# A change to a kernel

A Trainium2 kernel in Tile. Each change is traced through the code before it is run; then its result is given, and at the end why.

## The inputs

From the reference program:

~~~python
D_MODEL = 1024
BATCH = 1
SEQ = 256
DEPTH = 2
N_MIXERS = 2
N_HEADS = 16
HEAD_DIM = D_MODEL // N_HEADS
MOBA_BLOCK = 256
MOBA_TOPK = 3
Q_CHUNK = 32
ROPE_THETA = 10000.0
CONV_WIDTH = 3
D_FF = 2816
RMS_EPS = 1e-6
NEG_INF = -1e30
N_CONV_LAYERS = (DEPTH + 1) // 2
N_ATTN_LAYERS = DEPTH // 2
kernel_name = "hybrid_shortconv_moba_convffn"
_drawn_inputs = setup_inputs
def setup_inputs(seed: int = 0) -> dict:
    key = jax.random.key(seed)
    ks = jax.random.split(key, 16)
    D = D_MODEL
    f32 = jnp.float32
    def nrm(k, shape, scale):
        return jax.random.normal(k, shape, dtype=f32) * scale
    return {
        "x": nrm(ks[0], (BATCH, SEQ, D), 1.0),
        "mix_norm": 1.0 + nrm(ks[1], (DEPTH, D), 0.02),
        "sc_w_in": nrm(ks[2], (N_CONV_LAYERS, D, 3 * D), D ** -0.5),
        "sc_w_conv": nrm(ks[3], (N_CONV_LAYERS, CONV_WIDTH, D), CONV_WIDTH ** -0.5),
        "sc_w_out": nrm(ks[4], (N_CONV_LAYERS, D, D), D ** -0.5),
        "moba_w_qkv": nrm(ks[5], (N_ATTN_LAYERS, D, 3 * D), D ** -0.5),
        "moba_w_o": nrm(ks[6], (N_ATTN_LAYERS, D, D), D ** -0.5),
        "ffn_norm": 1.0 + nrm(ks[7], (DEPTH, D), 0.02),
        "ffn_w_up": nrm(ks[8], (DEPTH, D, 2 * D_FF), D ** -0.5),
        "ffn_w_conv": nrm(ks[9], (DEPTH, CONV_WIDTH, 2 * D_FF), CONV_WIDTH ** -0.5),
        "ffn_w_down": nrm(ks[10], (DEPTH, D_FF, D), D_FF ** -0.5),
        "final_norm": 1.0 + nrm(ks[11], (D,), 0.02),
    }
def setup_inputs(seed=0):
    import zlib
    import numpy as np
    out = dict(_drawn_inputs(seed))
    spreads = {}
    factors = {'ffn_norm': 3.469, 'final_norm': 2.827}
    for name, (base, spread) in spreads.items():
        noise = np.random.default_rng([zlib.crc32(name.encode()), seed]).standard_normal(out[name].shape)
        drawn = base * np.exp(spread * noise) if base else spread * noise
        out[name] = __import__('jax').numpy.asarray(drawn.astype(out[name].dtype))
    for name, factor in factors.items():
        out[name] = (out[name] * factor).astype(out[name].dtype)
    return out
~~~

## The kernel

This version passes the check below.

~~~python
from contextlib import ExitStack
from functools import partial
import numpy as np
import concourse.bass as bass
import concourse.tile as tile
from concourse import mybir
from concourse._compat import with_exitstack
F32 = mybir.dt.float32
F32R = mybir.dt.float32r
AF = mybir.ActivationFunctionType
ALU = mybir.AluOpType
P = 128
D = 1024
T = 256
DFF = 2816
NH = 16
HD = 64
ND = D // P
NF = DFF // P
EPS = 1e-6
NEG = -1e30
U = 1024
LAG_MIX = 3
LAG_FFN = 4
NG = 4
GROUPS = 4
LOADS = 4
SPLITS = 6
NBIG = 14
NT = 10
LINE = 128
INPUTS_AT = {0: 0, "out": 0, 1: 0, "down0": 0, 2: 0, "o": 0, 3: 0, "down1": 0}
NPS = 7
def in_turn(w):
    return w.reshape(*w.shape[:-1], -1, 2).swapaxes(-1, -2).reshape(w.shape)
WARM = 7
FIRST = [(0, ((0, 0),)), (0, ((0, 1), (0, 2)))]
FIRST += [(k, tuple((j, i) for i in range(3))) for k, j in ((0, 1), (1, 0), (1, 1))]
FIRST += [(k, tuple((j, i) for j in range(2) for i in range(3))) for k in range(2, ND)]
def weight_plan():
    plan = [("first", n) for n in range(len(FIRST))]
    for j in range(ND):
        if j > 1:
            plan += [("in", 0, 1, j), ("in", 0, 2, j), ("in", 0, 0, j)]
        if j >= LAG_MIX:
            plan.append(("out", 0, j - LAG_MIX))
    plan += [("out", 0, j) for j in range(ND - LAG_MIX, ND)]
    for layer in range(2):
        if layer == 1:
            for g in range(GROUPS):
                plan += [(n, g, half) for n in "qk" for half in range(2)]
                if g in (0, GROUPS - 1):
                    plan += [("v", g // 2, c) for c in range(4)]
            plan += [("o", m) for m in range(ND)]
        for j in range(NF):
            plan += [("up", layer, 0, j), ("up", layer, 1, j)]
            if j >= LAG_FFN:
                plan.append(("down", layer, j - LAG_FFN))
        plan += [("down", layer, j) for j in range(NF - LAG_FFN, NF)]
    return plan
PLAN = weight_plan()
INDEX = {k: i for i, k in enumerate(PLAN)}
NU = len(PLAN)
def weights_at(u, part):
    n = PLAN[u]
    if n[0] == "v" or n[:2] == ("down", 1):
        return 64
    if n[0] == "up" and n[1] == 1 and n[3] > LAG_FFN:
        return 16 if part == "lo" else 48
    second = {"first": n[1] % 2, "in": n[2:3] == (2,), "out": True, "down": False, "up": n[2:3] == (1,)}
    return 16 if second.get(n[0], n[-1] % 2) else 48
WIDTH = [P * len(FIRST[k[1]][1]) if k[0] == "first" else U for k in PLAN]
CHUNKS = [[0, 1, 2, 3, 4], [5, 6], [7, 8], [9, 10]]
while CHUNKS[-1][-1] + 1 < NU:
    _s = CHUNKS[-1][-1] + 1
    CHUNKS.append(list(range(_s, min(_s + 2, NU))))
CHUNK_OF = {u: (c, sum(WIDTH[v] for v in us if v < u)) for c, us in enumerate(CHUNKS) for u in us}
CHUNK_WIDTH = [sum(WIDTH[u] for u in us) for us in CHUNKS]
CHUNK_START = [P * sum(CHUNK_WIDTH[:c]) for c in range(len(CHUNKS))]
class InOrder:
    def __init__(self, tc, engine):
        self.tc, self.engine, self.last = tc, engine, None
    def __getattr__(self, name):
        f = getattr(self.engine, name)
        def call(*args, **kw):
            r = f(*args, **kw)
            if self.last is not None:
                self.tc.add_manual_dep(
                    r.ins,
                    self.last.name,
                    mybir.DependencyInfo(
                        mybir.DependencyClass.NoSync, mybir.DependencyReason.DATA
                    ),
                    reason="issue order",
                )
            self.last = r.ins
            return r
        return call
@with_exitstack
def trunk(ctx: ExitStack, tc: tile.TileContext, x, wall, small, ropes, masks, final, out):
    nc = tc.nc
    V, S, G, E, Q = (
        InOrder(tc, e) for e in (nc.vector, nc.scalar, nc.gpsimd, nc.tensor, nc.sync)
    )
    cp = ctx.enter_context(tc.tile_pool(name="cp", bufs=1))
    wp = ctx.enter_context(tc.tile_pool(name="wp", bufs=LOADS))
    ap_ = ctx.enter_context(tc.tile_pool(name="act", bufs=2))
    pp = ctx.enter_context(tc.tile_pool(name="pp", bufs=4, space=bass.MemoryType.PSUM))
    head = cp.tile([P, NG * ND + 2 * T], F32, name="head")
    gn_c = head[:, : NG * ND]
    xt = [head[:, NG * ND :].rearrange("p (a t) -> p a t", a=2)]
    xt += [cp.tile([P, 2, T], F32, name=f"xt{i}") for i in range(1, 4)]
    sm = cp.tile([P, 3 * ND + 2 * 3 * 2 * NF], F32, name="sm")
    rope = cp.tile([P, 3, T], F32, name="rope")
    mk = cp.tile([P, P + T], F32, name="mk")
    ones = cp.tile([P, P], F32, name="ones")
    eps = cp.tile([P, 80], F32, name="eps")[:, 0:1]
    ones_r = cp.tile([P, P + 80], F32R, name="ones_r")[:, :P]
    def line(pool, w, off=0, dtype=F32, **kw):
        return pool.tile([P, -(-(off + w) // LINE) * LINE], dtype, **kw)[:, off : off + w]
    class Turned:
        def __init__(self, places):
            self.columns = places.rearrange("p a i -> p i a")
            self.places = places
    def by_place(v):
        return v.rearrange("p (i a) -> p a i", a=2)
    def turned(**kw):
        return Turned(ap_.tile([P, T], F32R, **kw).rearrange("p (a i) -> p a i", a=2))
    def gain(i, m):
        return gn_c[:, i * ND + m : i * ND + m + 1]
    def mix_tap(t, j):
        o = t * ND + j
        return sm[:, o : o + 1]
    def ffn_tap(layer, t, half, j):
        o = 3 * ND + ((layer * 3 + t) * 2 + half) * NF + j
        return sm[:, o : o + 1]
    state = {"dma": 0, "split": 0}
    raw, hi, lo = {}, {}, {}
    def load_chunk(queue=None):
        c = state["dma"]
        state["dma"] += 1
        w = CHUNK_WIDTH[c]
        raw[c] = wp.tile([P, w], F32, name=f"raw{c}", tag="raw", bufs=LOADS)
        if queue is None:
            load_part(Q, c, 0, w)
    def load_part(queue, c, a, b):
        s = CHUNK_START[c]
        src = wall[s : s + P * CHUNK_WIDTH[c]].rearrange("(p f) -> p f", p=P)
        queue.dma_start(raw[c][:, a:b], src[:, a:b])
    def load_unit(queue, u):
        c, o = CHUNK_OF[u]
        load_part(queue, c, o, o + WIDTH[u])
    def load_x(queue, *ks):
        o = NG * ND
        a, b = o + ks[0] * T if ks[0] else 0, o + (ks[-1] + 1) * T
        if ks[-1] < 2:
            dst = head[:, a:b]
        else:
            dst = xt[ks[0] // 2][:, ks[0] % 2 : ks[-1] % 2 + 1, :].rearrange("p a t -> p (a t)")
        queue.dma_start(dst, x[:, a:b])
    def split_next(later=False):
        u = state["split"]
        if u >= NU:
            return
        state["split"] += 1
        c, o = CHUNK_OF[u]
        while state["dma"] <= min(c + LOADS - 1, len(CHUNKS) - 1):
            load_chunk()
        w = WIDTH[u]
        src = raw[c][:, o : o + w]
        at = {n: weights_at(u, n) for n in ("hi", "lo")}
        hi[u], lo[u] = (
            line(wp, U + 127 - at[n], at[n], F32R, name=f"{n}{u}", tag=n, bufs=SPLITS)[:, :w]
            for n in ("hi", "lo")
        )
        if u < 2:
            V.tensor_copy(hi[u], src)
            V.tensor_sub(lo[u], src, hi[u].bitcast(F32))
            if u == 0:
                scaled(0, (0,), nm0)
            return
        S.activation(hi[u], src, AF.Copy)
        low = partial(V.tensor_sub, lo[u], src, hi[u].bitcast(F32))
        if later:
            return low
        low()
    def unit(key):
        u = INDEX[key]
        while state["split"] <= u:
            split_next()
        return hi[u], lo[u]
    tasks = []
    def spawn(*gens):
        tasks.extend(gens)
    def slot(splits=1, ahead=True):
        for _ in range(splits if ahead else 0):
            split_next()
        def place(g):
            return g.__name__ != "gathered", (g.__name__ == "rotate") == ahead
        for g in sorted(tasks, key=place):
            if next(g, StopIteration) is StopIteration:
                tasks.remove(g)
        for _ in range(0 if ahead else splits):
            split_next()
    def bank(name, tag="b"):
        return pp.tile([P, 2, T], F32, name=name, tag=tag, bufs=4)
    class Norm:
        def __init__(self):
            self.xh, self.xl, self.sq, self.total = [None] * ND, [None] * ND, [], None
            self.plain, self.both = [None] * ND, [None] * ND
    def xslice(m):
        return xt[m // 2][:, m % 2, :]
    def square(i, pair, nm):
        nm.sq.append(pair_tile(f"sq{i}_{pair}"))
        S.activation(nm.sq[-1], xt[pair], AF.Square)
    def sum_squares(i, nm, early=False):
        if early:
            a = nm.sq[0]
            for pair in range(1, 4):
                V.tensor_add(a, a, nm.sq[pair])
                yield
        else:
            a, b, c, d = nm.sq
            V.tensor_add(a, a, b)
            V.tensor_add(c, c, d)
            yield
            V.tensor_add(a, a, c)
        total = half_tile(f"total{i}")
        V.tensor_add(total, a[:, 0, :], a[:, 1, :])
        nm.total = [
            ap_.tile([P, T], F32R, name=f"total{c}{i}", tag=f"total{c}", bufs=1) for c in "hl"
        ]
        V.tensor_copy(nm.total[0], total)
        V.tensor_sub(nm.total[1], total, nm.total[0].bitcast(F32))
    def scaled(i, ms, nm):
        for m in ms:
            tile_ = ap_.tile([P, 2 * T], F32R, name=f"x{i}_{m}", tag=f"x{m}", bufs=1)
            if i == 2:
                x_ = xslice(m).rearrange("p (a i) -> p a i", a=2)
                parts = tile_.rearrange("p (c a i) -> p c a i", c=2, a=2)
                nm.plain[m] = tuple(tile_[:, c * T : (c + 1) * T] for c in range(2))
            else:
                x_ = by_place(xslice(m))
                parts = tile_.rearrange("p (a c i) -> p c a i", c=2, a=2)
                nm.both[m] = tile_.rearrange("p (a i) -> p i a", a=2)
            xh, xl = (Turned(parts[:, c]) for c in range(2))
            h, l = xh.places, xl.places
            S.activation(h, x_, AF.Copy, scale=gain(i, m))
            V.scalar_tensor_tensor(
                l, x_, gain(i, m), h.bitcast(F32), op0=ALU.mult, op1=ALU.subtract
            )
            nm.xh[m], nm.xl[m] = xh.columns, xl.columns
    def prep(i, pair, nm, splits=2):
        scaled(i, (2 * pair, 2 * pair + 1), nm)
        if pair:
            square(i, pair - 1, nm)
        if pair == 3:
            square(i, pair, nm)
            sums = sum_squares(i, nm)
            next(sums)
            for _ in range(splits):
                split_next()
            next(sums, None)
    def table(func):
        t = line(ap_, 1, name="table", tag="table", bufs=1)
        S.activation(t, ones[:, 0:1], func)
    def finish_norm(i, nm, squared=False, tag="b"):
        ps = bank(f"ss{i}", tag=tag)
        for part, total in enumerate(nm.total):
            E.matmul(
                ps[:, 0, :], ones_r, total, start=part == 0, stop=part == 1, skip_group_check=True
            )
        rms = line(ap_, T, name=f"rms{i}", tag="rms", bufs=1)
        S.activation(rms, ps[:, 0, :], AF.Sqrt, bias=eps, scale=1.0 / D)
        nm.r = line(ap_, T, name=f"rstd{i}", tag="rstd", bufs=2)
        V.reciprocal(nm.r, rms)
        if squared:
            nm.r2 = ap_.tile([P, T], F32, name=f"rstd2{i}", tag="rstd2", bufs=1)
            V.tensor_mul(nm.r2, nm.r, nm.r)
    def by_token(nm):
        nm.rc = line(ap_, 2, name="rc", tag="rc", bufs=1)
        diagonal = half_tile("diagonal")
        for t in range(2):
            V.tensor_tensor_reduce(
                diagonal[:, :P], nm.r[:, t * P : (t + 1) * P], ident,
                op0=ALU.mult, op1=ALU.add, scale=1.0, scalar=0.0, accum_out=nm.rc[:, t : t + 1],
            )
    def passes(dst, w, a, start, stop):
        wh, wl = w
        ah, al = a
        kw = {"skip_group_check": True}
        E.matmul(dst, wh, ah, start=start, stop=False, **kw)
        E.matmul(dst, wh, al, start=False, stop=False, **kw)
        E.matmul(dst, wl, ah, start=False, stop=stop, **kw)
    def project(dst, w, nm, ks=range(ND), start=True):
        wh, wl = w
        for k in ks:
            s = slice(k * P, (k + 1) * P)
            passes(
                dst, (wh[:, s], wl[:, s]), (nm.xh[k], nm.xl[k]), start=start and k == 0, stop=k == ND - 1
            )
    def project_both(dst, w, nm, ks=range(ND)):
        wh, wl = w
        kw = {"skip_group_check": True}
        for k in ks:
            s = slice(k * P, (k + 1) * P)
            E.matmul(
                dst.rearrange("p c t -> p (c t)"), wh[:, s], nm.both[k], start=k == 0, stop=False, **kw
            )
            E.matmul(dst[:, 0, :], wl[:, s], nm.xh[k], start=False, stop=k == ND - 1, **kw)
    class Accum:
        def __init__(self, name):
            self.b = [bank(f"{name}{i}", tag="a") for i in range(4)]
        def add(self, key, a, first, last, ms=range(ND)):
            wh, wl = unit(key)
            for m in ms:
                s = slice(m * P, (m + 1) * P)
                passes(
                    self.b[m // 2][:, m % 2, :],
                    (wh[:, s], wl[:, s]),
                    a,
                    start=first and m % 2 == 0,
                    stop=last,
                )
        def finish(self, keys, parts, then):
            for pair in range(4):
                for m in (2 * pair, 2 * pair + 1):
                    for n, (key, a) in enumerate(zip(keys, parts)):
                        self.add(key, a, False, n == len(keys) - 1, [m])
                V.tensor_add(xt[pair], xt[pair], self.b[pair])
                if pair:
                    then(pair - 1)
            then(3)
    class TokenAccum:
        def __init__(self, name):
            self.b = [
                [bank(f"{name}{t}{h}").rearrange("p a t -> p (a t)") for h in range(2)]
                for t in range(2)
            ]
        def seed(self, t, h, x):
            S.activation(self.b[t][h], x, AF.Copy)
        def add(self, key, a, first, last, ts=range(2), cols=((0, 512), (512, D))):
            wh, wl = (w.rearrange("p (h a i) -> p h i a", h=2, a=2) for w in unit(key))
            kw = {"skip_group_check": True}
            for t in ts:
                ah, al = (v[:, t * P : (t + 1) * P] for v in a)
                for c0, c1 in cols:
                    s = (slice(None), c0 // 512, slice(c0 % 512 // 2, (c0 % 512 + c1 - c0) // 2))
                    if c0 == self.CUT:
                        dst = self.end
                    else:
                        dst = self.b[t][c0 // 512][:, c0 % 512 : c0 % 512 + c1 - c0]
                    E.matmul(dst, ah, wh[s], start=False, stop=False, **kw)
                    E.matmul(dst, al, wh[s], start=False, stop=False, **kw)
                    E.matmul(dst, ah, wl[s], start=False, stop=last, **kw)
        CUT = 768
        def finish(self, keys, parts, then):
            self.end = bank("end", tag="a")[:, 0, :]
            S.activation(self.end, self.b[1][1][:, self.CUT - 512 :], AF.Copy)
            both, last = ((0, 512), (512, D)), len(keys) - 1
            norm = self.norm(0, self.b[0], (0, 512, D))
            for n, (key, a) in enumerate(zip(keys, parts)):
                for cols in both:
                    self.add(key, a, False, n == last, [0], [cols])
                    if n == last:
                        next(norm)
            cuts = (0, 512, self.CUT, D)
            b = (self.b[1][0], self.b[1][1][:, : self.CUT - 512], self.end)
            norm = self.norm(1, b, cuts)
            for cols in zip(cuts, cuts[1:]):
                for n, (key, a) in enumerate(zip(keys, parts)):
                    self.add(key, a, False, n == last, [1], [cols])
                next(norm)
        def norm(self, t, b, cuts):
            ss, rms, r = (
                ap_.tile([P, 4], F32, name=f"{n}4_{t}", tag=f"{n}4", bufs=2)
                for n in ("ss", "rms", "r")
            )
            of = [pair_tile(f"of{t}{h}").rearrange("p a t -> p (a t)") for h in range(2)]
            of = [of[c // 512][:, c % 512 : c % 512 + e - c] for c, e in zip(cuts, cuts[1:])]
            gains = [gain_row[:, c:e] for c, e in zip(cuts, cuts[1:])]
            sq = pair_tile(f"sq4_{t}").rearrange("p a t -> p (a t)")
            last = len(b) - 1
            for n, v in enumerate(b):
                square = sq[:, : cuts[n + 1] - cuts[n]]
                S.activation(square, v, AF.Square, scale=D**-0.5, accum_out=ss[:, n : n + 1])
                if n == last:
                    break
                V.tensor_mul(of[n], v, gains[n])
                so_far = ss[:, n : n + 1]
                V.tensor_scalar(
                    ss[:, 3:4], so_far, EPS if n == 0 else ss[:, 3:4], None, op0=ALU.add
                )
                yield
            S.activation(rms[:, 0:1], ss[:, last : last + 1], AF.Sqrt, bias=ss[:, 3:4])
            V.reciprocal(r[:, 0:1], rms[:, 0:1])
            rows = out[t * P : (t + 1) * P]
            S.activation(of[0], of[0], AF.Copy, scale=r[:, 0:1])
            V.scalar_tensor_tensor(
                of[last], b[last], r[:, 0:1], gains[last], op0=ALU.mult, op1=ALU.mult
            )
            (S if t else Q).dma_start(rows[:, 0:512], of[0])
            Q.dma_start(rows[:, cuts[last] : D], of[last])
            if last == 2:
                V.tensor_scalar(of[1], of[1], r[:, 0:1], None, op0=ALU.mult)
                Q.dma_start(rows[:, cuts[1] : cuts[2]], of[1])
            yield
    def split_act(h, l, v):
        S.activation(h, v, AF.Copy)
        V.tensor_sub(l, v, h.bitcast(F32))
    def half_tile(name):
        return ap_.tile([P, T], F32, name=name, tag="t", bufs=NT)
    def pair_tile(name):
        return ap_.tile([P, 2, T], F32, name=name, tag="big", bufs=NBIG)
    def split_turned(name, v):
        h, l = (turned(name=name + c, tag="ps" + c, bufs=NPS) for c in "hl")
        split_act(h.places, l.places, by_place(v))
        return h.columns, l.columns
    def split_tiles(name, kind):
        return tuple(
            line(ap_, T, INPUTS_AT[kind], F32R, name=name + c, tag="ps" + c, bufs=NPS) for c in "hl"
        )
    def taps(*parts):
        for y, src, w in parts:
            S.activation(y, src, AF.Copy, scale=w(2))
        for t in (1, 0):
            o = 2 - t
            for y, src, w in parts:
                V.scalar_tensor_tensor(
                    y[:, o:], src[:, : T - o], w(t), y[:, o:], op0=ALU.mult, op1=ALU.add
                )
    V.memset(ones, 1.0)
    V.memset(eps, EPS)
    V.tensor_copy(ones_r, ones)
    for _ in range(4):
        load_chunk("by unit")
    load_unit(Q, 0)
    load_x(S, 0)
    load_unit(S, 1)
    load_unit(Q, 2)
    load_x(Q, 1)
    load_unit(Q, 3)
    load_unit(Q, 4)
    load_x(Q, 2)
    load_unit(Q, 5)
    load_x(Q, 3)
    load_unit(Q, 6)
    load_x(Q, 4, 5)
    load_unit(Q, 7)
    load_unit(Q, 8)
    load_x(Q, 6, 7)
    load_unit(Q, 9)
    load_unit(Q, 10)
    Q.dma_start(sm, small)
    ident = mk[:, 0:P]
    causal1 = mk[:, P : P + T]
    causal0 = causal1[:, P:T]
    table(AF.Sqrt)
    nm0 = nm = Norm()
    busy = bank("busy", tag="a")
    for _ in range(WARM):
        E.matmul(busy[:, 0, :P], ones, ones, start=True, stop=True)
    ys = {}
    def mix_cv(j, cv_ps, out_y):
        cn, cv, y = (half_tile(f"{n}{j}") for n in ("cn", "cv", "y"))
        V.tensor_mul(cn, cv_ps[:, 0, :], nm0.r2)
        V.tensor_mul(cv, cv_ps[:, 1, :], cn)
        yield
        taps((y, cv, lambda t: mix_tap(t, j)))
        G.tensor_mul(y, y, nm0.r)
        out_y.append(y)
    def mix_b(j, b_ps, in_y, wait=1):
        for _ in range(wait):
            yield
        yb = half_tile(f"yb{j}")
        V.tensor_mul(yb, b_ps[:, 0, :], in_y[0])
        yield
        ys[j] = split_turned(f"ys{j}", yb)
    firsts = [(bank(f"cv{j}", tag="a"), bank(f"b{j}", tag="a")) for j in range(2)]
    sums = sum_squares(0, nm, True)
    for n, (k, cols) in enumerate(FIRST):
        if k and cols[0] == (0, 0):
            scaled(0, (k,), nm)
            unit(("first", n))
            if k % 2 == 0:
                square(0, k // 2 - 1, nm)
            if k in (5, 7):
                next(sums)
        wh, wl = unit(("first", n))
        three = [(wh, nm.xh[k]), (wh, nm.xl[k]), (wl, nm.xh[k])]
        for w, x_ in three if n else three[::2] + three[1:2]:
            for c, (j, i) in enumerate(cols):
                E.matmul(
                    firsts[j][i // 2][:, i % 2, :],
                    w[:, c * P : (c + 1) * P],
                    x_,
                    start=k == 0 and w is wh and x_ is nm.xh[k] and i != 1,
                    stop=k == 7 and w is wl,
                    skip_group_check=True,
                )
    square(0, 3, nm)
    for _ in sums:
        pass
    for _ in range(3):
        split_next()
    finish_norm(0, nm, squared=True)
    for j, (cv_ps, b_ps) in enumerate(firsts):
        box = []
        spawn(mix_cv(j, cv_ps, box), mix_b(j, b_ps, box, 2 + j))
    for j in range(2, ND):
        cv_ps, b_ps, box = bank(f"cv{j}"), bank(f"b{j}"), []
        project(cv_ps[:, 0, :], unit(("in", 0, 1, j)), nm)
        slot(1 + (j in (4, 7)))
        project(cv_ps[:, 1, :], unit(("in", 0, 2, j)), nm, start=False)
        spawn(mix_cv(j, cv_ps, box))
        slot()
        project(b_ps[:, 0, :], unit(("in", 0, 0, j)), nm)
        spawn(mix_b(j, b_ps, box))
        slot()
        if j >= LAG_MIX:
            if j == LAG_MIX:
                acc = Accum("mo")
            acc.add(("out", 0, j - LAG_MIX), ys[j - LAG_MIX], j == LAG_MIX, False)
            slot()
    for j in range(ND - LAG_MIX, ND - 2):
        acc.add(("out", 0, j), ys[j], False, False)
        slot()
    while tasks:
        slot(0)
    nm = Norm()
    acc.finish(
        [("out", 0, j) for j in (ND - 2, ND - 1)],
        [ys[j] for j in (ND - 2, ND - 1)],
        lambda pair: prep(1, pair, nm),
    )
    def ffn(layer, nm, i, then):
        acc, ps = (TokenAccum if then is None else Accum)(f"fo{layer}"), {}
        gus = {}
        tag = "ab"[then is not None]
        gns = {}
        def gathered(j, h):
            S.activation(gns[j][:, h, :], gus[j][h][:, 1, :], AF.Copy)
            V.tensor_add(gns[j][:, h, :], gus[j][h][:, 0, :], gns[j][:, h, :])
            yield
        def whole(j):
            gn, y = gns.pop(j), pair_tile(f"gy{layer}_{j}")
            s, p = half_tile(f"s{layer}_{j}"), half_tile(f"p{layer}_{j}")
            V.tensor_mul(gn, gn, nm.r[:, None, :].to_broadcast([P, 2, T]))
            yield
            taps(*((y[:, h, :], gn[:, h, :], partial(ffn_tap, layer, half=h, j=j)) for h in range(2)))
            yield
            S.activation(s, y[:, 0, :], AF.Silu)
            V.tensor_mul(p, s, y[:, 1, :])
            yield
            if layer == 0:
                ps[j] = split_turned(f"ps{layer}_{j}", p)
                return
            ps[j] = split_tiles(f"ps{layer}_{j}", f"down{layer}")
            split_act(*ps[j], p)
        for j in range(NF):
            if layer == 0 and j == 2:
                Q.dma_start(rope, ropes)
                Q.dma_start(mk, masks)
            gu = gus[j] = [bank(f"gu{layer}_{j}_{h}", tag=tag) for h in range(2)]
            gns[j] = pair_tile(f"gn{layer}_{j}")
            wg, wu = unit(("up", layer, 0, j)), unit(("up", layer, 1, j))
            if j == 0:
                for ks in ((0, 1), (2, 3), (4, 5), (6, 7)):
                    project_both(gu[0], wg, nm, ks)
                    project_both(gu[1], wu, nm, ks)
                spawn(gathered(0, 0), gathered(0, 1))
                if then is None:
                    spawn(turn(acc))
                slot()
                slot()
            else:
                project_both(gu[0], wg, nm)
                spawn(gathered(j, 0))
                slot()
                project_both(gu[1], wu, nm)
                spawn(gathered(j, 1))
                if j == 1:
                    finish_norm(i, nm, tag=tag)
                    table(AF.Silu)
                    spawn(whole(0))
                spawn(whole(j))
                slot()
            if j >= LAG_FFN:
                acc.add(("down", layer, j - LAG_FFN), ps[j - LAG_FFN], j == LAG_FFN, False)
                slot()
        last = range(NF - 2 - (then is None), NF)
        for j in range(NF - LAG_FFN, last[0]):
            acc.add(("down", layer, j), ps[j], False, False)
            slot()
        while tasks:
            slot(0)
        table(AF.Sqrt)
        acc.finish([("down", layer, j) for j in last], [ps[j] for j in last], then)
    nm2 = Norm()
    ffn(0, nm, 1, lambda pair: prep(2, pair, nm2))
    nm = nm2
    vts = cp.tile([P, 2, NH, HD], F32, name="vts")
    vt = [vts[:, t] for t in range(2)]
    ohl = line(ap_, 4 * ND * T // 2, INPUTS_AT["o"], F32R, name="ohl", tag="ohl", bufs=1)
    ohl = ohl.rearrange("p (c g a t) -> p c g a t", c=2, a=2, t=T)
    qkr, probs, pts, os_, held = {}, {}, {}, {}, []
    def rotate(n, g, i, ps):
        a, b = pair_tile(f"{n}a{g}"), pair_tile(f"{n}b{g}")
        def product(dst, half, turns):
            V.tensor_mul(
                dst.rearrange("p c (a i) -> p c a i", a=2),
                by_place(ps[half][:, i, :])[:, None].to_broadcast([P, 2, 2, T // 2]),
                turns.rearrange("p c (a i) -> p c a i", a=2),
            )
        product(a, 0, rope[:, 1:3, :])
        yield
        product(b, 1, rope[:, 0:2, :])
        V.tensor_add(a, a, b)
        qkr[n, g] = a
    def group(g):
        ps = [bank(f"qk{g}_0"), None]
        for i, n in enumerate("qk"):
            if g == 0 and i == 0:
                ps[1] = bank(f"qk{g}_1")
                units = [unit((n, g, half)) for half in range(2)]
                for ks in ((0, 1), (2, 3), (4, 5), (6, 7)):
                    for half in range(2):
                        project(ps[half][:, 0, :], units[half], nm, ks)
            for half in range(2):
                if ps[half] is None:
                    ps[half] = bank(f"qk{g}_{half}")
                if g or i:
                    project(ps[half][:, i, :], unit((n, g, half)), nm, start=i == 0)
                if half == 0:
                    (held.append if g == 0 else spawn)(rotate(n, g, i, ps))
                slot(ahead=g < 2)
                yield
    def v_stage(half):
        vps = [bank(f"v{half}_{t}").rearrange("p a t -> p (a t)") for t in range(2)]
        for c in range(4):
            wh, wl = (
                w.rearrange("p (k a i) -> p k i a", k=2, a=2) for w in unit(("v", half, c))
            )
            for k2 in range(2):
                k = 2 * c + k2
                s = (slice(None), k2)
                for t in range(2):
                    ts_ = slice(t * P, (t + 1) * P)
                    xh, xl = (x_[:, ts_] for x_ in nm.plain[k])
                    kw = {"skip_group_check": True}
                    E.matmul(vps[t], xh, wh[s], start=k == 0, stop=False, **kw)
                    E.matmul(vps[t], xl, wh[s], start=False, stop=False, **kw)
                    E.matmul(vps[t], xh, wl[s], start=False, stop=k == 7, **kw)
            if c == 3:
                spawn(evac_v(half, vps))
            slot(ahead=half == 0)
            yield
    def evac_v(half, vps):
        for t in range(2):
            S.activation(
                vt[t][:, half * 8 : half * 8 + 8, :],
                vps[t].rearrange("p (h d) -> p h d", d=HD),
                AF.Copy,
                scale=nm.rc[:, t : t + 1],
            )
        yield
    SPANS = ((0, T, 1), (T, T + P, 0))
    def scores(g):
        q, k = qkr.pop(("q", g)), qkr.pop(("k", g))
        ps = [bank(f"s{g}_{h}", tag="a").rearrange("p a t -> p (a t)") for h in range(4)]
        for half in range(2):
            for c0, c1, t in SPANS:
                for h in range(4):
                    rows = slice(32 * h, 32 * h + 32)
                    E.matmul(
                        ps[h][:, c0:c1],
                        q[rows, half, t * P : (t + 1) * P],
                        k[rows, half, : c1 - c0],
                        start=half == 0 and t == 1,
                        stop=half == 1,
                        skip_group_check=True,
                    )
        spawn(softmax(g, ps))
        if g:
            next(tasks[-1])
    def softmax(g, ps):
        sm = [pair_tile(f"sm{g}_{h}").rearrange("p a t -> p (a t)") for h in range(4)]
        mx, nmx, sums, inv = (
            line(ap_, 8, name=f"{n}{g}", tag=n) for n in ("mx", "nmx", "sums", "inv")
        )
        parts = [(2 * h + t, h, slice(c0, c1)) for h in range(4) for c0, c1, t in SPANS]
        for c, h, cols in parts:
            V.tensor_tensor_reduce(
                sm[h][:, cols], ps[h][:, cols], causal1 if c % 2 else causal0,
                op0=ALU.add, op1=ALU.max, scale=1.0, scalar=NEG, accum_out=mx[:, c : c + 1],
            )
            if c % 4 == 2:
                two = slice(2 * h - 2, 2 * h + 2)
                V.tensor_scalar(nmx[:, two], mx[:, two], -(HD**-0.5), None, op0=ALU.mult)
        if g == 0:
            yield
        for c, h, cols in parts:
            v = sm[h][:, cols]
            S.activation(
                v, v, AF.Exp, bias=nmx[:, c : c + 1], scale=HD**-0.5, accum_out=sums[:, c : c + 1]
            )
        yield
        V.reciprocal(inv, sums)
        for c, h, cols in parts:
            v = sm[h][:, cols]
            V.tensor_scalar(v, v, inv[:, c : c + 1], None, op0=ALU.mult)
        probs[g] = sm
    def transpose(g):
        sm = probs.pop(g)
        pts[g] = []
        for h in range(4):
            pt = bank(f"pt{g}_{h}", tag="a").rearrange("p a t -> p (a t)")
            E.transpose(pt[:, 0:P], sm[h][:, T : T + P], ident)
            E.transpose(pt[:, P:T], sm[h][:, 0:P], ident)
            E.transpose(pt[:, T : T + P], sm[h][:, P:T], ident)
            sb = pair_tile(f"ptsb{g}_{h}").rearrange("p a t -> p (a t)")[:, : T + P]
            S.activation(sb, pt[:, : T + P], AF.Copy)
            pts[g].append(sb)
    def values(g, now=False):
        pt = pts.pop(g)
        o = bank(f"o{g}")
        for e in range(2):
            for t in range(2):
                for h in (2 * e, 2 * e + 1):
                    E.matmul(
                        o[h % 2 * HD : (h % 2 + 1) * HD, e, t * P : T],
                        vt[t][:, 4 * g + h, :],
                        pt[h][:, T * t : T * t + (T if t == 0 else P)],
                        start=e == 0 and t == 0,
                        stop=t == 1,
                        skip_group_check=True,
                    )
        hl = [ohl[:, c, g].rearrange("p e (a i) -> p e a i", a=2) for c in range(2)]
        for e in range(2):
            os_[2 * g + e] = tuple(v[:, e].rearrange("p a i -> p i a") for v in hl)
        def split_values():
            split_act(*hl, o.rearrange("p e (i a) -> p e a i", a=2))
            yield
        spawn(split_values())
        if now:
            next(tasks[-1])
    def stage(*gens):
        for g in gens:
            yield from g
    steps = stage(group(0), v_stage(0))
    for n, _ in enumerate(steps):
        if n == 2:
            finish_norm(2, nm)
            V.tensor_mul(rope, rope, nm.r[:, None, :].to_broadcast([P, 3, T]))
            spawn(*held)
            table(AF.Exp)
        if n == 5:
            by_token(nm)
        if n == 7:
            scores(0)
    for g in range(1, GROUPS):
        last = g == GROUPS - 1
        steps = stage(group(g), *([v_stage(1)] if last else []))
        for n, _ in enumerate(steps):
            if n == 0 and g > 1:
                scores(g - 1)
                values(g - 2)
            if n == 3:
                transpose(g - 1)
            if n == 4:
                scores(g)
    transpose(GROUPS - 1)
    ao = [bank(f"ao{pair}") for pair in range(2)]
    def part(m, ks):
        ps = ao[m // 2]
        wh, wl = unit(("o", m))
        for k in ks:
            s = slice(k * P, (k + 1) * P)
            passes(
                ps[:, m % 2, :],
                (wh[:, s], wl[:, s]),
                os_[k],
                start=m % 2 == 0 and k == 0,
                stop=k == ND - 1,
            )
    early = range(ND // 2)
    part(0, early)
    part(1, early)
    split_next()
    values(GROUPS - 2, True)
    values(GROUPS - 1, True)
    table(AF.Sqrt)
    part(2, early)
    ao += [bank(f"ao{pair}", tag="a") for pair in range(2, 4)]
    blocks = vts.rearrange("p t n d -> p (t n d)").rearrange("p (j m a) -> p j m a", m=ND, a=32)
    rest = {}
    def turn_pair(pair):
        V.transpose(
            blocks[:, :, 2 * pair : 2 * pair + 2, :].rearrange("p j m a -> p m j a"),
            xt[pair].rearrange("p m (j a) -> p m j a", a=32),
        )
    def turn(acc):
        turn_pair(3)
        yield
        rows = blocks.rearrange("p (t q) m a -> p t q (m a)", t=2)
        moved = rest["moved"]
        for i in range(4):
            for q in range(4):
                Q.dma_start(
                    moved[32 * q : 32 * q + 32, :, i * T : (i + 1) * T], rows[32 * i : 32 * i + 32, :, q]
                )
            if i % 2:
                yield
        for _ in range(3):
            yield
        for t in range(2):
            for h in range(2):
                acc.seed(t, h, moved[:, t, h * 2 * T : (h + 1) * 2 * T])
            yield
    nm = Norm()
    for pair in range(4):
        for m in (2 * pair, 2 * pair + 1):
            part(m, range(ND // 2 if m < 3 else 0, ND))
            if m % 2 == 0:
                low = split_next(later=True)
        V.tensor_add(xt[pair], xt[pair], ao[pair])
        low()
        scaled(3, (2 * pair, 2 * pair + 1), nm)
        slot()
        if pair:
            square(3, pair - 1, nm)
            turn_pair(pair - 1)
    square(3, 3, nm)
    for _ in sum_squares(3, nm):
        pass
    late = line(ap_, 4 * ND * T // 2, 0, F32, name="late", tag="ohl", bufs=1)
    rest["moved"] = late[:, : 2 * D].rearrange("p (t c) -> p t c", t=2)
    gain_row = late[:, 2 * D : 3 * D]
    Q.dma_start(gain_row, final.to_broadcast([P, D]))
    ffn(1, nm, 3, None)
def shape_constants():
    half = HD // 2
    inv = np.float32(10000.0) ** (-np.arange(half, dtype=np.float32) / np.float32(half))
    ang = np.arange(T, dtype=np.float32)[:, None] * inv.astype(np.float32)[None, :]
    cos, sin = np.cos(ang).T, np.sin(ang).T
    c4, s4 = np.concatenate([cos] * 4, 0), np.concatenate([sin] * 4, 0)
    ropes = np.stack([-s4, c4, s4], 1).astype(np.float32)
    masks = np.zeros((P, P + T), np.float32)
    masks[:, :P] = np.eye(P)
    row, col = np.arange(P)[:, None], np.arange(P)[None, :]
    masks[:, 2 * P : 3 * P] = np.where(col <= row, 0.0, NEG)
    return ropes, masks
def kernel(**inputs):
    import concourse.bacc as bacc
    from concourse.bass_utils import run_bass_kernel_spmd
    a = {k: np.asarray(v) for k, v in inputs.items()}
    order = np.arange(D).reshape(4, ND, 32).transpose(1, 0, 2).reshape(-1)
    for k in ("x", "mix_norm", "ffn_norm", "sc_w_out", "moba_w_o"):
        a[k] = a[k][..., order]
    for k in ("sc_w_in", "ffn_w_up", "moba_w_qkv"):
        a[k] = a[k][:, order]
    a["ffn_w_down"] = [a["ffn_w_down"][0][:, order], a["ffn_w_down"][1]]
    def columns(w, c):
        return w[:, c].reshape(ND, P, len(c)).transpose(1, 0, 2)
    def head_columns(base, g, half):
        h = base + 4 * g * HD + np.arange(4 * HD).reshape(4, 2, HD // 2)
        return h[:, half].reshape(-1)
    def weight(key):
        kind = key[0]
        if kind == "first":
            k, cols = FIRST[key[1]]
            w = a["sc_w_in"][0].reshape(ND, P, 3, ND, P)[k][:, [1, 2, 0]]
            return np.stack([w[:, i, j] for j, i in cols], 1)
        if kind == "in":
            return columns(a["sc_w_in"][0], key[2] * D + key[3] * P + np.arange(P))
        if kind == "out":
            return a["sc_w_out"][0][key[2] * P : (key[2] + 1) * P]
        if kind == "up":
            return columns(a["ffn_w_up"][key[1]], key[2] * DFF + key[3] * P + np.arange(P))
        if kind == "down":
            w = a["ffn_w_down"][key[1]][key[2] * P : (key[2] + 1) * P]
            return in_turn(w.reshape(P, 2, 512)) if key[1] else w
        if kind == "v":
            w = a["moba_w_qkv"][0][:, 2 * D + key[1] * 512 : 2 * D + (key[1] + 1) * 512]
            return in_turn(w.reshape(ND, P, 512)[2 * key[2] : 2 * key[2] + 2].transpose(1, 0, 2))
        if kind in "qk":
            return columns(a["moba_w_qkv"][0], head_columns(D * "qk".index(kind), *key[1:]))
        return columns(a["moba_w_o"][0], key[1] * P + np.arange(P))
    units = [np.ascontiguousarray(weight(k)).reshape(P, -1) for k in PLAN]
    wall = np.concatenate(
        [np.concatenate([units[u] for u in us], 1).reshape(-1) for us in CHUNKS]
    )
    gains = np.stack([a["mix_norm"][0], a["ffn_norm"][0], a["mix_norm"][1], a["ffn_norm"][1]])
    small = np.concatenate(
        [a["sc_w_conv"][0].reshape(3 * ND, P), a["ffn_w_conv"].reshape(2 * 3 * 2 * NF, P)]
    ).T
    ropes, masks = shape_constants()
    x = a["x"][0].T.reshape(ND, P, T).transpose(1, 0, 2).reshape(P, ND * T)
    arrays = {
        "x": np.concatenate([gains.reshape(NG * ND, P).T, x], 1),
        "wall": wall,
        "small": small,
        "ropes": ropes,
        "masks": masks,
        "final": a["final_norm"].reshape(1, D),
    }
    arrays = {k: np.ascontiguousarray(v) for k, v in arrays.items()}
    nc = bacc.Bacc("TRN2", target_bir_lowering=False, num_devices=1)
    args = [
        nc.dram_tensor(n, v.shape, mybir.dt.from_np(v.dtype), kind="ExternalInput").ap()
        for n, v in arrays.items()
    ]
    args.append(nc.dram_tensor("out", (T, D), F32, kind="ExternalOutput").ap())
    with tile.TileContext(nc) as tc:
        trunk(tc, *args)
    r = run_bass_kernel_spmd(nc, [arrays], core_ids=[0])
    got = np.asarray(r.results[0]["out"])
    return np.ascontiguousarray(got.reshape(1, T, D))
~~~

## The check

Each version is built for the chip and then run in the instruction-level simulator with its race detector on. The run must end, and the outputs must be finite and agree with the reference within bounds. A version can fail by a data race, a semaphore race, a deadlock, NaN or inf, wrong values, a read of memory that it has not written, or a refusal by the build. The simulator fills memory that was never written with NaN and refuses most reads of bytes that still belong to an earlier tile. Tile gives a tile its slot at its first write; tiles of one tag take their slots in the order in which the code first writes them, while other ready work may be reordered; a deadlock over slots is found when the kernel is built.

## Change 1, to the kernel above

~~~diff
--- before.py
+++ after.py
@@ -327,6 +327,8 @@
                 for m in (2 * pair, 2 * pair + 1):
                     for n, (key, a) in enumerate(zip(keys, parts)):
                         self.add(key, a, False, n == len(keys) - 1, [m])
+                if state["split"] < INDEX[keys[0]] + SPLITS:
+                    split_next()
                 V.tensor_add(xt[pair], xt[pair], self.b[pair])
                 if pair:
                     then(pair - 1)
~~~

### Trace

1. The diff has one hunk, in `Accum.finish`. In each pair trip, after the matmuls of that pair and before the `V.tensor_add` into `xt[pair]`, it may call `split_next()`. The guard is `state["split"] < INDEX[keys[0]] + SPLITS`. It touches tags `hi` and `lo` (6 slots each), tag `raw`, the queues of S and V, and the counter `state["split"]`. No shape, PSUM bank or semaphore is named.

2. Unit numbers from `weight_plan`. `FIRST` gives 0..10. Mixer j=2 is 11..13, and j=3..7 are 14..33 at four units each. The outs 5, 6, 7 are 34, 35, 36. Layer 0 up/down is 37..102. Group 0 q/k is 103..106, v half 0 is 107..110, g1 111..114, g2 115..118, g3 119..122, v half 1 123..126, and o is 127..134.

3. The counter up to the first `finish`. It is 11 after `FIRST`, and 14 after the three `split_next()` calls. j=2 has three slots: 17. j=3 has four: 21. j=4 has five (one slot is double): 26. j=5: 30. j=6: 34. j=7, double again: 39. The single add of out 5 with its slot: 40. `slot(0)` adds nothing.

4. First `finish`: `keys[0]` is 35, so the bound is 41. At pair 0, 40 < 41 and unit 40 is split, giving 41; pairs 1..3 do nothing. Does unit 40 take a live slot? It takes the slot of 34, whose matmuls were issued before `finish`. Raw tiles: `split_next` loads chunk c+3 into the slot of chunk c-1, whose units are all split already. The added call itself closes.

5. `prep(1, 3, nm)` makes two splits, units 41 and 42, over the slots of 35 and 36, after all of their matmuls. The counter is 43 with 36 the last unit used, so the lead is 6; it was 5 without the change.

6. Layer 0. j=0 reads 37 and 38, then two slots split 43 and 44 over exactly those. From j=1 on, every unit is read and then one slot splits the unit six above: 39 then 45, 40 then 46. After j=21 the counter is 105, and after downs 18 and 19 it is 107. Do these waits point only backward? Each split follows the reader of its slot in the code, and `gathered` empties the gu banks in the same slot call. No cycle arises here.

7. Second `finish`: `keys[0]` is 101, the bound is 107, and 107 < 107 is false, so nothing is added. `prep(2, 3, nm2)` splits 107 and 108 over 101 and 102. The counter is 109 and the lead is still 6.

8. Attention. Group 0 reads 103..106 and splits 109..112; v half 0 gives 113..116; g1 117..120; g2 121..124; g3 125..128; v half 1 129..132. Each unit is wholly read before its slot call. After `transpose(GROUPS - 1)` the counter is 133.

9. Next come `part(0, early)`, `part(1, early)`, `split_next()`. `early` is k=0..3, so unit 127 has been only half read. The call now splits unit 133, and 133 - 6 = 127. Without the change it would be 132 over 126, which v half 1 has finished. Is 127 read again? Yes: in the pair loop, m=0 gives `part(m, range(ND // 2 if m < 3 else 0, ND))`, that is k=4..7 from the same `unit(("o", 0))`.

10. Can those matmuls run while S waits for the slot? They read `os_[4]`..`os_[7]`. `values` fills `os_[2 * g + e]`, so these belong to groups 2 and 3, and `values(GROUPS - 2, True)` and `values(GROUPS - 1, True)` stand after the `split_next()`. Their data comes from `split_act`, which begins with `S.activation(h, v, AF.Copy)`. `InOrder` ties that activation behind `S.activation(hi[133], src, AF.Copy)`, and the Trainium skill's PSUM page describes the ScalarE queue as strict FIFO.

11. The cycle: writing hi[133] needs the slot of hi[127]; its release needs the late matmuls of part 0; these need `os_[4]`; that needs a later S activation; that stands behind the write of hi[133]. All six slots hold 127..132, none of which has a finished reader set, so no other slot is free. Reordering is barred by the manual dependencies.

12. The added access in `finish` is sound, but its extra unit of lead persists to the o projection and closes a slot cycle on every schedule. No earlier fault was found, so the forecast is a deadlock over the `hi` slots, likely reported when the kernel is built.

Verdict before the run: it deadlocks (chance of passing: 3 in 100).

### Result

The version deadlocked.

~~~text
DeadlockException: Deadlock detected!
Tile hi133_4493 (needed by I-4495, InstActivation from kernel.py::86) is waiting for a slot of tag 'hi' of pool 'wp' (bufs=6); all of that tag's slots are held by hi127_4256, hi128_4286, hi129_4330, hi130_4401, hi131_4419, hi132_4437.
Tile raw69_4570 (needed by I-4571, InstDMACopy from kernel.py::86) is waiting for a slot of tag 'raw' of pool 'wp' (bufs=4); all of that tag's slots are held by raw65_4254, raw66_4328, raw67_4417, raw68_4491.
If the tiles on a line above must be live at the same time, raise bufs= for their tag or give some of them another tag.
  line 916, in kernel: with tile.TileContext(nc) as tc:
~~~

## Trying a fix

Steps 9 to 11 found this: hi133 wants the slot of half-read hi127, with hi127 to hi132 holding all 6; raw69 waits behind it. The repair tried here keeps that split off the half-read unit, so the bare `split_next()` before `values` gets a guard; change 1 stays whole.

~~~diff
--- before.py
+++ after.py
@@ -789,5 +789,6 @@
     part(0, early)
     part(1, early)
-    split_next()
+    if state["split"] < INDEX["o", 0] + SPLITS:
+        split_next()
     values(GROUPS - 2, True)
     values(GROUPS - 1, True)
~~~

The bound is 127 + 6 = 133 and the counter is 133, so no split stands before `values`. In the pair loop unit 133 follows the late matmuls of unit 127, 134 those of 128, and so on to 140 over 134. The counter ends at 141, as in the kernel before the change, so layer 1 is unaltered. The remaining risk is a later fault that the deadlock hid; no slot count or space total grows. Chance of passing: 93 in 100.

The patched version passed the check.

The run confirms that holding back the split before `values` cures the deadlock; the patched version was not run on a chip. The new guard reads 133 < 133, so the call never fires and could simply be deleted. Unit 132 is already split in v half 1, and unit 133 is split in the pair loop, where the kernel before the change splits it too; change 1 and its lead through layer 0 and attention stay. A bound one lower in `finish` would read 40 < 40 and 106 < 106, so the added call would never fire: that would take change 1 back.

## Why change 1 failed

The deciding rule is in `InOrder`, which keeps the instructions of each engine in code order: a split may take the slots of a unit only when none of that unit's remaining readers needs, directly or through other work, an instruction ordered behind the split's own, on S for `hi` or on V for `lo`. Before the change a lead of five protected the fixed `split_next()`: it wrote unit 132 over 126, which v half 1 had finished. The fault arises while the build orders the instructions, so no program exists.

The trace in hindsight. The forecast was right, and by the real cause. Steps 9 to 11 hold and decided it. The result settles that the fault is found at build. The patched version passed with the added call in `finish` untouched, which bears out that this call is sound by itself and that the fault lay where its extra lead met the half-read unit.

To carry over. When a change advances a prefetch counter, carry the count forward to every later split, and check whether the tile whose slot it takes still has readers to come that depend on work ordered behind that split.
